# A change to a kernel

A Trainium2 kernel in Tile for eight cores. Each change is traced through the code before it is run; then its result is given, and at the end why.

## The inputs

From the reference program:

~~~python
D_MODEL = 1024
BATCH = 1
SEQ = 2048
DEPTH = 1
D_MIX = D_MODEL
D_HYENA = D_MIX // 2
D_POOL = D_MIX - D_HYENA
HYENA_ORDER = 2
SHORT_CONV = 3
FILTER_EMB = 33
FILTER_HIDDEN = 64
FILTER_INNER = 2
DECAY_TARGET = 1e-2
FAST_DECAY_PCT = 0.3
SLOW_DECAY_PCT = 1.5
POOL_WINDOWS = (2, 4, 8, 16)
N_POOL_GROUPS = len(POOL_WINDOWS)
POOL_GROUP = D_POOL // N_POOL_GROUPS
D_HY_STREAMS = (HYENA_ORDER + 1) * D_HYENA
D_IN_PROJ = D_HY_STREAMS + D_HYENA + 2 * D_POOL
DEEPNORM_ALPHA = (2.0 * DEPTH) ** 0.25
DEEPNORM_BETA = (8.0 * DEPTH) ** -0.25
LN_EPS = 1e-5
kernel_name = "hybrid_hyena_pool_adaln_deepnorm_encoder"
_drawn_inputs = setup_float32
def setup_float32(seed: int = 0) -> dict:
    key = jax.random.key(0)
    ks = jax.random.split(key, 21)
    f32 = jnp.float32
    def nrm(k, shape, scale):
        return jax.random.normal(k, shape, f32) * scale
    n = DEPTH
    return {
        "x": nrm(ks[0], (BATCH, SEQ, D_MODEL), 1.0),
        "c": nrm(ks[1], (BATCH, D_MODEL), 1.0),
        "w_ada": nrm(ks[2], (n, D_MODEL, 3 * D_MODEL), 0.5 * D_MODEL ** -0.5),
        "b_ada": nrm(ks[3], (n, 3 * D_MODEL), 0.02),
        "w_in": nrm(ks[4], (n, D_MODEL, D_IN_PROJ), D_MODEL ** -0.5),
        "b_in": nrm(ks[5], (n, D_IN_PROJ), 0.02),
        "conv_w": nrm(ks[6], (n, SHORT_CONV, D_HY_STREAMS), SHORT_CONV ** -0.5),
        "conv_b": nrm(ks[7], (n, D_HY_STREAMS), 0.02),
        "filt_w1": nrm(ks[8], (n, FILTER_EMB, FILTER_HIDDEN), FILTER_EMB ** -0.5),
        "filt_b1": nrm(ks[9], (n, FILTER_HIDDEN), 0.1),
        "filt_w_inner": nrm(ks[10], (n, FILTER_INNER, FILTER_HIDDEN, FILTER_HIDDEN), FILTER_HIDDEN ** -0.5),
        "filt_b_inner": nrm(ks[11], (n, FILTER_INNER, FILTER_HIDDEN), 0.1),
        "filt_w_out": nrm(ks[12], (n, FILTER_HIDDEN, HYENA_ORDER * 2 * D_HYENA),
                          FILTER_HIDDEN ** -0.5 * (SEQ / 8.0) ** -0.5),
        "filt_freq": 1.0 + nrm(ks[13], (n, FILTER_HIDDEN), 0.1),
        "hyena_bias": nrm(ks[14], (n, HYENA_ORDER, D_HYENA), 1.0),
        "pool_w": nrm(ks[15], (n, N_POOL_GROUPS, POOL_GROUP, POOL_GROUP), POOL_GROUP ** -0.5),
        "pool_scale": 1.0 + nrm(ks[16], (n, D_POOL), 0.1),
        "w_out": nrm(ks[17], (n, D_MIX, D_MODEL), D_MIX ** -0.5 * DEEPNORM_BETA),
        "b_out": nrm(ks[18], (n, D_MODEL), 0.02),
        "ln_g": 1.0 + nrm(ks[19], (n, D_MODEL), 0.05),
        "ln_b": nrm(ks[20], (n, D_MODEL), 0.02),
    }
def setup_float32(seed=0):
    import zlib
    import numpy as np
    out = dict(_drawn_inputs(seed))
    spreads = {}
    factors = {'b_in': 3.832, 'pool_scale': 8.0, 'b_out': 8.0, 'ln_b': 2.95}
    for name, (base, spread) in spreads.items():
        noise = np.random.default_rng([zlib.crc32(name.encode()), seed]).standard_normal(out[name].shape)
        drawn = base * np.exp(spread * noise) if base else spread * noise
        out[name] = jnp.asarray(drawn.astype(out[name].dtype))
    for name, factor in factors.items():
        out[name] = (out[name] * factor).astype(out[name].dtype)
    return out
def setup_inputs():
    return {k: jnp.asarray(v).astype(jnp.bfloat16) for k, v in setup_float32(0).items()}
~~~

## The kernel

This version passes the check below. Parts that the changes do not touch are left out, as marked.

~~~python
import math
from contextlib import ExitStack
import ml_dtypes
import numpy as np
import concourse.bass as bass
import concourse.tile as tile
from concourse import mybir
from concourse.libnrt import PhysicalAddress, get_dma_mask_from_physical, logical_to_physical_core_id
BF = mybir.dt.bfloat16
F32 = mybir.dt.float32
ACT = mybir.ActivationFunctionType
ALU = mybir.AluOpType
GROUPS = [list(range(8))]
L = 2048
N = 4096
MAGIC = 12582912.0
TWO_PI_DOWN = 6.283185
# ... lines 18 to 29 left out
    return np.ascontiguousarray(np.asarray(a, dtype=np.float64).astype(np.float32).astype(ml_dtypes.bfloat16))
def _constants():
# ... lines 32 to 37 left out
    zt = z.reshape(8, 2, 2, 64, 33)
    out["z"] = _bf(zt.transpose(0, 4, 1, 3, 2).reshape(8, 33, 256))
    lo, hi = math.log(1e-2) / 1.5, math.log(1e-2) / 0.3
# ... lines 41 to 47 left out
    dec = sign[None] * np.exp(-tt[None] * delta[:, None, None])
    dec = dec.reshape(8, 32, 2, 64, 64).transpose(0, 2, 3, 4, 1)
# ... lines 50 to 73 left out
    c_, s_ = np.cos(phi), np.sin(phi)
    bf = np.zeros((2, 64, 32, 2, 64))
# ... lines 76 to 80 left out
    bi = np.zeros((2, 64, 32, 2, 64))
# ... lines 82 to 88 left out
    for win in WINDOWS:
# ... lines 90 to 92 left out
        def block(ti, to, width):
            src = np.arange(128 * ti, 128 * ti + 128)[:, None]
            dst = to + np.arange(width)[None, :]
# ... lines 96 to 102 left out
_C = _constants()
def kernel(tc, ins, outs):
    nc = tc.nc
    out = outs[0]
    ins = {k: v[tuple(slice(None) for _ in v.shape)] for k, v in ins.items()}
    cst = {k: nc.inline_tensor(v, name="c_" + k) for k, v in _C.items()}
# ... lines 109 to 111 left out
    with ExitStack() as es:
        pool = es.enter_context(tc.sbuf_pool(name="sb", bufs=1))
        pool2 = es.enter_context(tc.sbuf_pool(name="sb2", bufs=2))
        psA = es.enter_context(tc.psum_pool(name="psA", bufs=4))
        psB = es.enter_context(tc.psum_pool(name="psB", bufs=4))
        es.enter_context(tc.manual_schedule(engines={ET.SP, ET.Pool, ET.Activation, ET.PE, ET.DVE}))
        def ps(p=psA, dtype=F32):
            if dtype == BF:
                return p.tile([128, 1024], BF, tag="ps", name="psb")
            return p.tile([128, 512], F32, tag="ps", name="psf")
        def sb(shape, name, dtype=BF, tag=None):
            return pool.tile(shape, dtype, name=name, tag=tag or name)
        PADL = 2
        mats = sb([128, 1024], "mats")
        ID = mats[:, 0:128]
        FA = mats[:, 128:256]
        FU = mats[:, 256:512]
        AI = mats[:, 512:768]
# ... lines 130 to 136 stand in the diff
        w1 = sb([33, 64], "w1")
        wi = sb([128, 2, 128], "wi")
        frows = sb([4, 64], "frows")
        wfo = sb([128, 2, 64], "wfo")
        hbias = sb([128, 2, 64], "hbias")
        dec = sb([128, 64, 32], "dec", tag="dR")
        wsb = sb([128, 8, 384], "wsb")
        wsm = sb([128, 8, 384], "wsm", tag="wz")
        wpin = sb([128, 8, 128], "wpin")
        pw = sb([128, 64], "pw")
        vrows = sb([6, 6, 64], "vrows")
        band = sb([128, 640], "band")
        hE = sb([128, 64, 64], "hE", tag="hEkre")
# ... lines 150 to 156 stand in the diff
        warm = sb([128, 1], "warm", F32)
        nc.vector.memset(warm[:], 0.0)
        pidg = nc.gpsimd.partition_id()
        nc.gpsimd.memset(wi[:], 0.0)
        nc.gpsimd.memset(vrows[:], 0.0)
        nc.scalar.dma_start(out=rows[:], in_=ins["c"].rearrange("o (k p) -> (o k) p", p=128))
        nc.scalar.dma_start(out=mats[:, 0:128], in_=cst["mats"][:, 0:128])
# ... lines 164 to 169 left out
        pid = nc.sync.partition_id()
# ... lines 171 to 178 left out
        nc.gpsimd.dma_start(out=vrows[1:4, 0:3, :], in_=ins["conv_w"][0].rearrange("j (s q) -> j s q", q=512)[:, :, bass.ds(pidg * 64, 64)])
        nc.gpsimd.dma_start(out=vrows[4:5, 0:3, :], in_=ins["conv_b"].rearrange("o (s q) -> o s q", q=512)[:, :, bass.ds(pidg * 64, 64)])
        nc.gpsimd.dma_start(out=vrows[5:6, 4, :], in_=ins["pool_scale"])
        xg = x[0].rearrange("(h i s b) d -> h i s b d", h=2, i=2, s=8)[1]
        for i in range(2):
            nc.sync.dma_start(out=xown[64 * i:64 * i + 64, :], in_=xg[i, bass.ds(pid, 1), :, :].rearrange("s b d -> (s b) d"))
        for n in range(2):
# ... lines 186 to 195 stand in the diff
        nc.vector.memset(hE[64:128, :, 0:32], 0.0)
        pA = sb([128, 2052], "pA", tag="pA")
        sA = sb([128, 2048], "sA", tag="sA")
        pB = sb([64, 2052], "pB")
        q1A = sb([128, 2048], "q1A", tag="qA")
        q1B = sb([64, 2048], "q1B")
        sB = sb([64, 2048], "sB")
        for t_ in (pA, pB):
            nc.vector.memset(t_[:, 0:PADL], 0.0)
            nc.vector.memset(t_[:, PADL + 2048:PADL + 2050], 0.0)
        drA = nc.dram_tensor("drA", [2, 32, 4096], BF)
        zz = sb([128, 2, 1024], "zz", tag="zz")
# ... lines 208 to 223 stand in the diff
        nc.scalar.activation(out=sc[:], in_=pt[:, 0:8], func=ACT.Silu)
        nc.tensor.transpose(pt[:, 8:11], brow[:], ID[0:3, 0:3])
        bada = sb([128, 3], "bada", F32)
        nc.vector.tensor_copy(bada[:], pt[:, 8:11])
        pm = ps(psB)
        for m in range(3):
# ... lines 230 to 232 left out
        msend = sb([128, 3], "msend", F32)
        nc.vector.tensor_add(msend[:], pm[:, 0:3], bada[:])
        pf = ps(psB)
        for h in range(2):
            nc.tensor.matmul(pf[64 * h:64 * h + 64, 0:4], lhsT=frows[:], rhs=ID[0:4, 0:4], start=True, stop=True)
        fs = sb([128, 1], "fs", F32)
        nc.vector.tensor_scalar(out=fs[:], in0=pf[:, 0:1], scalar1=1.0 / (2 * math.pi), scalar2=None, op0=ALU.mult)
        fb = sb([128, 3], "fb", F32)
        nc.vector.tensor_scalar(out=fb[:], in0=pf[:, 1:4], scalar1=fs[:], scalar2=None, op0=ALU.mult)
# ... lines 242 to 301 stand in the diff
            lo = 64 if m == 2 else 0
            pb = ps(psB)
            for k in range(8):
                nc.tensor.matmul(pb[lo:128, 0:1], lhsT=wsb[:, k, 128 * m + lo:128 * m + 128], rhs=shb[:, k:k + 1], start=(k == 0), stop=(k == 7))
            nc.vector.tensor_add(pbias[m][lo:128, :], pb[lo:128, 0:1], vecs[m][lo:128, 0:1])
            if m < 2:
                nc.vector.scalar_tensor_tensor(out=q1b[m][:], in0=pbias[m][:], scalar=vecs[m][:, 2:3], in1=vecs[m][:, 4:5], op0=ALU.mult, op1=ALU.add)
# ... lines 309 to 311 left out
        CUTS = (0, 510, 1022, 1534, 2048)
        def conv_ops(m, np_, p, q1, dst, i):
            v = vecs[m]
            lo, hi = CUTS[i], CUTS[i + 1]
            n = hi - lo
            sl = slice(512 * i, 512 * i + 512)
            ops = []
            if m:
                ops.append(lambda: nc.vector.tensor_scalar(out=q1[0:np_, sl], in0=p[0:np_, PADL + 512 * i:PADL + 512 * i + 512], scalar1=v[0:np_, 2:3],
                                                           scalar2=v[0:np_, 4:5], op0=ALU.mult, op1=ALU.add))
            t_ = {}
            def first():
                t_[0], t_[1] = (pool2.tile([128, 514], BF, name="cq%d" % q) for q in range(2))
                nc.vector.tensor_scalar(out=t_[0][0:np_, 0:n], in0=p[0:np_, PADL + lo - 1:PADL + hi - 1], scalar1=v[0:np_, 1:2], scalar2=None, op0=ALU.mult)
            ops.append(first)
            ops.append(lambda: nc.vector.tensor_scalar(out=t_[1][0:np_, 0:n], in0=p[0:np_, PADL + lo + 1:PADL + hi + 1], scalar1=v[0:np_, 3:4], scalar2=None, op0=ALU.mult))
            ops.append(lambda: nc.vector.tensor_add(t_[0][0:np_, 0:n], q1[0:np_, lo:hi], t_[0][0:np_, 0:n]))
            ops.append(lambda: nc.vector.tensor_add(dst[0:np_, lo:hi], t_[0][0:np_, 0:n], t_[1][0:np_, 0:n]))
            return ops
        def proj_vx(i):
# ... lines 332 to 338 stand in the diff
            if i:
                eng = nc.sync if i == 3 else nc.gpsimd
                lo, hi = (0, 512) if i == 1 else ((512, 1024) if i == 2 else (1024, 2048))
                for h in range(2):
                    eng.dma_start(
                        out=drA[h, lo // 64:hi // 64, :].rearrange("a (c b) -> c a b", b=64),
                        in_=sA[64 * h:64 * h + 64, lo:hi].rearrange("p (a b) -> p a b", b=64))
        kk = sb([128, 64, 64], "kk", tag="kkkim")
        wfog = wfo[:].rearrange("p o (g c) -> p c o g", c=2)
        def taps_mm(bb):
            pk = ps(psB)
            for b8 in range(8):
                b = 8 * bb + b8
                for c2 in range(2):
                    nc.tensor.matmul(pk[64 * c2:64 * c2 + 64, 64 * b8:64 * b8 + 64], lhsT=hE[:, b, :],
                                     rhs=wfog[:, c2, :, :], start=True, stop=True)
            return pk
        def taps_mul(bb, pk):
            nc.vector.tensor_mul(
                kk[:, :, 8 * bb:8 * bb + 8].rearrange("p (o g) b -> p b o g", o=2),
                pk[:].rearrange("p (b o g) -> p b o g", b=8, o=2),
                dec[:, 8 * bb:8 * bb + 8, :].unsqueeze(2).to_broadcast([128, 8, 2, 32]))
            if bb == 0:
                for c2 in range(2):
                    p0 = 64 * c2
                    nc.vector.tensor_add(
                        kk[p0:p0 + 1, :, 0], kk[p0:p0 + 1, :, 0],
                        hbias[p0:p0 + 1, :, :].rearrange("p o (g c) -> p c (o g)", c=2)[:, c2, :])
        gbc = sb([128, 1024], "gbc")
        def gate_rows(h):
            pgb = ps(psB)
            for i in range(4):
# ... lines 371 to 430 stand in the diff
        nc.sync.dma_start(out=wsb[:, :, 320:384], in_=wv[:, :, 5, bass.ds(pid * 64, 64)])
        nc.sync.dma_start(out=wo[:, 0:4, :], in_=ins["w_out"][0, 0:512, :].rearrange("(k p) n -> p k n", p=128))
        nc.sync.dma_start(out=band[:], in_=cst["band"][bass.ds(pid // 2, 1), :, :].rearrange("o p f -> (o p) f"))
        nc.sync.dma_start(out=bob[:], in_=ins["b_out"].to_broadcast([128, 1024]))
        nc.sync.dma_start(out=xres[:], in_=x[0].rearrange("(j s p) d -> s p j d", j=2, s=8)[bass.ds(pid, 1), :, :, :].rearrange("s p j d -> (s p) j d"))
        for t_, nm in ((lng, "ln_g"), (lnb, "ln_b")):
            nc.sync.dma_start(out=t_[:], in_=ins[nm].to_broadcast([128, 1024]))
# ... lines 438 to 476 stand in the diff
        pg2 = sb([128, 2052], "pg2", tag="pA")
        pgT = sb([128, 16, 128], "pgT", tag="sA")
# ... lines 479 to 543 stand in the diff
                def mm(lo, hi, b, off, start, stop):
                    nc.tensor.matmul(pq[:, 64 * (lo - a0):64 * (hi - a0)], lhsT=B_[b], rhs=pgT[:, lo + off:hi + off, 0:64],
                                     start=start, stop=stop, skip_group_check=True)
                if h:
                    mm(a0, a1, 3, -1, True, False)
                    mm(15, 16, 2, 0, False, False)
                    mm(a0, m1, 4, 1, False, False)
                else:
                    mm(a0, a1, 4, 1, True, False)
# ... lines 553 to 560 stand in the diff
                cc.remote_dma_broadcast_einops(recv[:], src[:].rearrange("p (j s) c -> p j s c", j=2), remote_sem=cc.sems[0],
                                               rearrange="R p j S c -> S p j R c")
                cc.wait_inc(cc.sems[0], 16, acquire=[recv[:]])
            return recv
        def to_lhs(recv, name, p):
            yT = sb([128, 2, 4, 128], name)
            pt_ = ps(p, BF)
            for j in range(2):
# ... lines 569 to 572 left out
                else:
                    nc.scalar.copy(yT[:, j, :, :], pt_[:, 512 * j:512 * j + 512])
            return yT
        work = []
        def fill(us):
            while us > 0 and work:
                try:
# ... lines 580 to 594 stand in the diff
            yield
        def long_conv(o, zin):
            ga = pool.tile([128, 32, 64], BF, name="ga", tag="zga")
            def stage_a(q):
                pa = ps()
                for i in range(4):
                    g = 4 * q + i
                    for ri in range(2):
                        nc.tensor.matmul(pa[64 * ri:64 * ri + 64, 128 * i:128 * i + 128], lhsT=zin[:, 64 * g:64 * g + 64],
                                         rhs=FU[:, 128 * ri:128 * ri + 128], start=True, stop=True)
                return pa
            def evac_a(q, pa):
                d = ga[:].rearrange("p k (c g) -> p g c k", c=4)[:, 4 * q:4 * q + 4, :, :]
                s_ = pa[:].rearrange("p (g c k) -> p g c k", c=4, k=32)
                if q % 2:
                    nc.vector.tensor_copy(d, s_)
# ... lines 611 to 619 stand in the diff
                for i in range(8):
                    k1 = 8 * q + i
                    nc.tensor.matmul(pu[:, 64 * i:64 * i + 64], lhsT=bfm[:, k1, :], rhs=ga[:, k1, :], start=True, stop=True)
                return pu
            def mult(q, pu):
                p12 = pool2.tile([128, 1024], BF, name="p12", tag="mlph")
# ... lines 626 to 631 left out
            def stage_q(q, p12):
                pq = ps()
                for i in range(8):
                    k1 = 8 * q + i
                    sl = slice(64 * i, 64 * i + 64)
# ... lines 637 to 639 left out
            def evac_q(q, pq):
                d = Q[:, :, 8 * q:8 * q + 8].rearrange("p (g c) k -> p k c g", c=4)
                s_ = pq[:].rearrange("p (k c g) -> p k c g", c=4, g=16)
                if q % 2:
                    nc.vector.tensor_copy(d, s_)
                else:
                    nc.scalar.copy(d, s_)
# ... lines 647 to 673 stand in the diff
                pr_ = ps(psA, BF)
                for i in range(8):
                    g = 8 * h + i
                    nc.tensor.transpose(pr_[:, 128 * i:128 * i + 128], Qf[:, 128 * g:128 * g + 128], ID)
                d = R[:, 8 * h:8 * h + 8, :, :].rearrange("p g r b -> p (g r b)")
                if h:
# ... lines 680 to 691 stand in the diff
        for h in range(2):
            py = ps()
            for ri in range(2):
# ... lines 695 to 703 stand in the diff
            py = ps()
            for i in range(8):
                g = 8 * h + i
                for ri in range(2):
                    for par in range(2):
                        nc.tensor.matmul(py[64 * par:64 * par + 64, 64 * i:64 * i + 64], lhsT=R[:, g, ri, :],
# ... lines 710 to 732 left out
        for j in range(2):
            s1 = sb([128, 2], f"s1{j}", F32)
            s2 = sb([128, 2], f"s2{j}", F32)
            for n in range(2):
                hv = xr[:, j, 512 * n:512 * n + 512]
# ... lines 738 to 753 left out
            for n in range(2):
                sl = slice(512 * n, 512 * n + 512)
# ... lines 756 to 759 left out
        with tc.collective(replica_groups=GROUPS, shared_outs=[allr[0][:], allr[1][:]], sems=4) as cc:
            for arm in tc.SwitchCoreId([ET.Pool], n=256):
                base = arm.logical - arm.logical % 8
                dst = logical_to_physical_core_id(base, arm.node_id_4, trn_type="TRN2")
                pa = PhysicalAddress.from_phys(dst, node_id=arm.node_id_4)
                mask = get_dma_mask_from_physical(arm.pa.phys, dst)
                rk = arm.logical % 8
                for j in range(2):
                    for n in range(2):
                        cc.remote_dma(allr[j][:, n, rk, :], res[:, j, 512 * n:512 * n + 512], remote_sem=cc.sems[2 * j + n], pid=pa.pnc, routing_id=pa.rid, dma_engine_mask=mask)
                if rk == 0:
                    for j in range(2):
                        n_inc = sum(bin(get_dma_mask_from_physical(
                            logical_to_physical_core_id(base + r, arm.node_id_4, trn_type="TRN2"), dst)).count("1") for r in range(8))
                        for n in range(2):
                            cc.wait_inc(cc.sems[2 * j + n], n_inc, acquire=[allr[j][:, n, :, :]])
# ... lines 776 to 780 left out
~~~

## The check

Each version is built for the chip and then run in the instruction-level simulator with its race detector on. The run must end, and the outputs must be finite and agree with the reference within bounds. A version can fail by a data race, a semaphore race, a deadlock, NaN or inf, wrong values, a read of memory that it has not written, or a refusal by the build. The simulator fills memory that was never written with NaN and refuses most reads of bytes that still belong to an earlier tile. Tile gives a tile its slot at its first write; tiles of one tag take their slots in the order in which the code first writes them, while other ready work may be reordered; a deadlock over slots is found when the kernel is built.

## Change 1, to the kernel above

~~~diff
--- before.py
+++ after.py
@@ -130,7 +130,7 @@
         AI2 = mats[:, 768:1024]
         rows = sb([8, 128], "crows")
         wada = sb([128, 8, 384], "wada", tag="wz")
-        xst = [sb([128, 4, 1024], "xst0", tag="bfm"), sb([128, 4, 1024], "xst1", tag="bim")]
+        xst = sb([128, 8, 1024], "xst", tag="wo")
         xown = sb([128, 1024], "xown", tag="z1")
         brow = sb([3, 128], "brow")
         zt = sb([33, 256], "zt")
@@ -150,7 +150,7 @@
         wv = w_in[0].rearrange("(k p) (s q) -> p k s q", p=128, q=512)
         wfv = ins["filt_w_out"][0].rearrange("p (o r c) -> p o r c", o=2, r=2)
         def xtile(n):
-            return xst[n // 4][:, n % 4, :]
+            return xst[:, n, :]
         def load_x(n):
             for h in range(2):
                 nc.sync.dma_start(out=xtile(n)[:, 512 * h:512 * h + 512], in_=x[0, 128 * n:128 * n + 128, 512 * h:512 * h + 512])
@@ -186,10 +186,12 @@
             load_x(n)
         for s_ in (0, 1):
             nc.sync.dma_start(out=wsb[:, :, 64 * s_:64 * s_ + 64], in_=wv[:, :, s_, bass.ds(pid * 64, 64)])
-        for n in range(2, 8):
+        for n in range(2, 5):
             load_x(n)
         for r in range(2):
             nc.sync.dma_start(out=wfo[64 * r:64 * r + 64, :, :], in_=wfv[:, :, r, bass.ds(pid * 64, 64)])
+        for n in range(5, 8):
+            load_x(n)
         eps = sb([128, 1], "eps", F32)
         nc.vector.memset(eps[:], 1e-5)
         nc.vector.memset(hE[0:64, :, 32:64], 0.0)
@@ -208,16 +210,20 @@
         U = pool.tile([128, 8, 1024], BF, tag="bigA", name="U")
         Ug = pool.tile([128, 2, 8, 512], BF, tag="bigB", name="Ug")
         uown = sb([128, 2, 8, 64], "uown", tag="yp")
-        def xt(n, act=False):
+        def xt_mm(n):
             px = ps(psA, BF)
             for k in range(8):
                 nc.tensor.transpose(px[:, 128 * k:128 * k + 128], xtile(n)[:, 128 * k:128 * k + 128], ID)
+            return px
+        def xt_ev(n, px, act=False):
             d = U[:, :, 128 * n:128 * n + 128]
             s_ = px[:].rearrange("p (k t) -> p k t", k=8)
             if act:
                 nc.scalar.copy(d, s_)
             else:
                 nc.vector.tensor_copy(d, s_)
+        def xt(n, act=False):
+            xt_ev(n, xt_mm(n), act)
         pt = ps(psB, BF)
         nc.tensor.transpose(pt[:, 0:8], rows[:], ID[0:8, 0:8])
         sc = sb([128, 8], "sc")
@@ -242,60 +248,15 @@
         hsend = sb([64, 256], "hsend")
         modT = sb([128, 8, 3], "modT", F32)
         hrecv = sb([64, 8, 256], "hrecv", tag="zga")
-        hprev = None
-        for layer in range(3):
-            pp = ps(psB)
-            if layer == 0:
-                for h in range(2):
-                    nc.tensor.matmul(pp[64 * h:64 * h + 64, 0:128], lhsT=w1[:], rhs=zt[:, 128 * h:128 * h + 128], start=True, stop=True)
-            else:
-                nc.tensor.matmul(pp[:, 0:128], lhsT=wi[:, layer - 1, :], rhs=hprev[:], start=True, stop=True)
-            y = pool2.tile([128, 128], F32, name="mlpy")
-            nc.scalar.activation(out=y[:], in_=pp[:, 0:128], func=ACT.Identity, scale=fs[:], bias=fb[:, layer:layer + 1])
-            r = pool2.tile([128, 128], F32, name="mlpr")
-            nc.vector.tensor_scalar(out=r[:], in0=y[:], scalar1=MAGIC, scalar2=MAGIC, op0=ALU.add, op1=ALU.subtract)
-            nc.vector.tensor_sub(r[:], y[:], r[:])
-            if layer < 2:
-                hprev = pool2.tile([128, 128], BF, name="mlph")
-                nc.scalar.activation(out=hprev[:], in_=r[:], func=ACT.Sin, scale=TWO_PI_DOWN)
-            else:
-                for h in range(2):
-                    nc.scalar.activation(out=hsend[:].rearrange("p (b a) -> p b a", a=4)[:, :, 2 * h:2 * h + 2],
-                                         in_=r[64 * h:64 * h + 64, :].rearrange("p (b a) -> p b a", a=2), func=ACT.Sin, scale=TWO_PI_DOWN)
-            if layer == 0:
-                px = ps(psA, BF)
-                for k in range(8):
-                    nc.tensor.transpose(px[:, 128 * k:128 * k + 128], xown[:, 128 * k:128 * k + 128], ID)
-                nc.vector.tensor_copy(uown[:].rearrange("p i k b -> p k i b"), px[:].rearrange("p (k i b) -> p k i b", k=8, i=2))
-            elif layer == 1:
-                xt(0, True)
-            else:
-                xt(1)
-        with tc.collective(replica_groups=GROUPS, shared_outs=[modT[:], hrecv[:], Ug[:]], sems=4) as cc:
-            cc.remote_dma_broadcast_einops(modT[:], msend[:], remote_sem=cc.sems[0], repeat="R p f -> S p R f")
-            cc.wait_inc(cc.sems[0], 16, acquire=[modT[:]])
-            cc.remote_dma_broadcast_einops(hrecv[:], hsend[:], remote_sem=cc.sems[1], repeat="R p f -> S p R f")
-            cc.wait_inc(cc.sems[1], 16, acquire=[hrecv[:]])
-            for i in range(2):
-                cc.remote_dma_broadcast_einops(Ug[:, i, :, :], uown[:, i, :, :].rearrange("p k b -> p (k b)"),
-                                               remote_sem=cc.sems[2 + i], repeat="R p f -> S p R f")
-                if i == 0:
-                    nc.gpsimd.dma_start(out=dec[:], in_=cst["dec"][bass.ds(pidg, 1), :, :].rearrange("o p f -> (o p) f"))
-                    for r in range(2):
-                        nc.gpsimd.dma_start(out=hbias[64 * r:64 * r + 1, :, :], in_=ins["hyena_bias"])
-            for i in range(2):
-                cc.wait_inc(cc.sems[2 + i], 16, acquire=[Ug[:, i, :, :]])
+        vecs = [sb([128, 6], f"vec{m}", F32) for m in range(3)]
         mod = modT[:].rearrange("p r f -> p (r f)")
+        sc1 = sb([128, 8], "sc1", F32)
+        shb = sb([128, 8], "shb")
+        gateb = sb([128, 8], "gateb")
         q1b = [sb([128, 1], f"q1b{m}", F32) for m in range(2)]
         pbias = [sb([128, 1], f"pbias{m}", F32) for m in range(3)]
-        sc1 = sb([128, 8], "sc1", F32)
-        nc.vector.tensor_scalar(out=sc1[:], in0=mod[:, 8:16], scalar1=1.0, scalar2=None, op0=ALU.add)
-        shb = sb([128, 8], "shb")
-        nc.vector.tensor_copy(shb[:], mod[:, 0:8])
-        gateb = sb([128, 8], "gateb")
-        nc.vector.tensor_copy(gateb[:], mod[:, 16:24])
-        def prep_scale(m):
-            for k in range(8):
+        def prep_scale(m, ks):
+            for k in ks:
                 nc.vector.tensor_scalar(out=wsm[:, k, 128 * m:128 * m + 128], in0=wsb[:, k, 128 * m:128 * m + 128],
                                         scalar1=sc1[:, k:k + 1], scalar2=None, op0=ALU.mult)
         def prep_bias(m):
@@ -332,7 +293,10 @@
             pj = ps(psB)
             project(0, i, pj, range(8))
             nc.scalar.activation(out=pA[:, PADL + 512 * i:PADL + 512 * i + 512], in_=pj[:], func=ACT.Identity, bias=pbias[0][:])
-            nc.scalar.activation(out=q1A[:, 512 * i:512 * i + 512], in_=pj[:], func=ACT.Identity, scale=vecs[0][:, 2:3], bias=q1b[0][:])
+            if i < 3:
+                nc.scalar.activation(out=q1A[:, 512 * i:512 * i + 512], in_=pj[:], func=ACT.Identity, scale=vecs[0][:, 2:3], bias=q1b[0][:])
+            else:
+                nc.vector.tensor_scalar(out=q1A[:, 512 * i:512 * i + 512], in0=pj[:], scalar1=vecs[0][:, 2:3], scalar2=q1b[0][:], op0=ALU.mult, op1=ALU.add)
         def conv_vx(i):
             for f in conv_ops(0, 128, pA, q1A, sA, i):
                 f()
@@ -371,60 +335,112 @@
                 k = 4 * h + i
                 nc.tensor.matmul(pgb[:, 128 * i:128 * i + 128], lhsT=gateb[:, k:k + 1].to_broadcast([128, 128]), rhs=ID, start=True, stop=True)
             nc.scalar.copy(gbc[:, 512 * h:512 * h + 512], pgb[:])
+        hprev = [None]
+        def mlp_mm(layer):
+            pp = ps(psB)
+            if layer == 0:
+                for h in range(2):
+                    nc.tensor.matmul(pp[64 * h:64 * h + 64, 0:128], lhsT=w1[:], rhs=zt[:, 128 * h:128 * h + 128], start=True, stop=True)
+            else:
+                nc.tensor.matmul(pp[:, 0:128], lhsT=wi[:, layer - 1, :], rhs=hprev[0][:], start=True, stop=True)
+            y = pool2.tile([128, 128], F32, name="mlpy")
+            nc.scalar.activation(out=y[:], in_=pp[:, 0:128], func=ACT.Identity, scale=fs[:], bias=fb[:, layer:layer + 1])
+            return y
+        def mlp_sin(layer, y):
+            r = pool2.tile([128, 128], F32, name="mlpr")
+            nc.vector.tensor_scalar(out=r[:], in0=y[:], scalar1=MAGIC, scalar2=MAGIC, op0=ALU.add, op1=ALU.subtract)
+            nc.vector.tensor_sub(r[:], y[:], r[:])
+            if layer < 2:
+                hprev[0] = pool2.tile([128, 128], BF, name="mlph")
+                nc.scalar.activation(out=hprev[0][:], in_=r[:], func=ACT.Sin, scale=TWO_PI_DOWN)
+            else:
+                for h in range(2):
+                    nc.scalar.activation(out=hsend[:].rearrange("p (b a) -> p b a", a=4)[:, :, 2 * h:2 * h + 2],
+                                         in_=r[64 * h:64 * h + 64, :].rearrange("p (b a) -> p b a", a=2), func=ACT.Sin, scale=TWO_PI_DOWN)
+        y_ = mlp_mm(0)
+        px = ps(psA, BF)
+        for k in range(8):
+            nc.tensor.transpose(px[:, 128 * k:128 * k + 128], xown[:, 128 * k:128 * k + 128], ID)
+        mlp_sin(0, y_)
+        nc.vector.tensor_copy(uown[:].rearrange("p i k b -> p k i b"), px[:].rearrange("p (k i b) -> p k i b", k=8, i=2))
+        x0 = xt_mm(0)
+        y_ = mlp_mm(1)
+        xt_ev(0, x0)
+        mlp_sin(1, y_)
+        y_ = mlp_mm(2)
+        x1 = xt_mm(1)
+        hv = hrecv[:].rearrange("p r (b i) -> p r b i", i=4)
         bfm = sb([128, 32, 128], "bfm")
         bim = sb([128, 32, 128], "bim")
-        wo = sb([128, 8, 1024], "wo")
         xres = sb([128, 2, 1024], "xres")
         lng = sb([128, 1024], "lng")
         lnb = sb([128, 1024], "lnb")
         bob = sb([128, 1024], "bob")
-        prep_scale(0)
-        xt(2, True)
-        xt(3)
-        vecs = []
+        with tc.collective(replica_groups=GROUPS, shared_outs=[modT[:]], sems=1) as cc:
+            cc.remote_dma_broadcast_einops(modT[:], msend[:], remote_sem=cc.sems[0], repeat="R p f -> S p R f")
+            cc.wait_inc(cc.sems[0], 16, acquire=[modT[:]])
+        nc.vector.tensor_scalar(out=sc1[:], in0=mod[:, 8:16], scalar1=1.0, scalar2=None, op0=ALU.add)
+        nc.vector.tensor_copy(shb[:], mod[:, 0:8])
+        prep_scale(0, range(3))
+        mlp_sin(2, y_)
+        with tc.collective(replica_groups=GROUPS, shared_outs=[hrecv[:], Ug[:]], sems=3) as cc:
+            cc.remote_dma_broadcast_einops(hrecv[:], hsend[:], remote_sem=cc.sems[2], repeat="R p f -> S p R f")
+            cc.wait_inc(cc.sems[2], 16, acquire=[hrecv[:]])
+            for i in range(2):
+                cc.remote_dma_broadcast_einops(Ug[:, i, :, :], uown[:, i, :, :].rearrange("p k b -> p (k b)"),
+                                               remote_sem=cc.sems[i], repeat="R p f -> S p R f")
+                if i == 0:
+                    nc.gpsimd.dma_start(out=dec[:], in_=cst["dec"][bass.ds(pidg, 1), :, :].rearrange("o p f -> (o p) f"))
+                    for r in range(2):
+                        nc.gpsimd.dma_start(out=hbias[64 * r:64 * r + 1, :, :], in_=ins["hyena_bias"])
+            nc.gpsimd.dma_start(out=mats[:, 128:1024], in_=cst["mats"][:, 128:1024])
+            nc.gpsimd.dma_start(out=bfm[:], in_=cst["bf"][:, :].rearrange("p (k m) -> p k m", m=128))
+            for s_, dst in ((2, 128), (3, 192)):
+                nc.gpsimd.dma_start(out=wsb[:, :, dst:dst + 64], in_=wv[:, :, s_, bass.ds(pidg * 64, 64)])
+            nc.gpsimd.dma_start(out=bim[:], in_=cst["bi"][:, :].rearrange("p (k m) -> p k m", m=128))
+            for i in range(2):
+                cc.wait_inc(cc.sems[i], 16, acquire=[Ug[:, i, :, :]])
+        prep_scale(0, range(3, 8))
+        xt_ev(1, x1, True)
+        xt(2)
+        xt(3, True)
         pv = ps(psB, BF)
         for m in range(3):
             nc.tensor.transpose(pv[:, 8 * m:8 * m + 6], vrows[:, 2 * m:2 * m + 2, :].rearrange("r s q -> r (s q)"), ID[0:6, 0:6])
         for m in range(3):
-            v = sb([128, 6], f"vec{m}", F32)
-            nc.vector.tensor_copy(v[:], pv[:, 8 * m:8 * m + 6])
-            vecs.append(v)
+            nc.vector.tensor_copy(vecs[m][:], pv[:, 8 * m:8 * m + 6])
         prep_bias(0)
+        xt(4)
+        xt(5, True)
         proj_vx(0)
-        xt(4)
-        xt(5)
-        xt(6, True)
-        xt(7)
-        nc.sync.dma_start(out=mats[:, 128:1024], in_=cst["mats"][:, 128:1024])
-        hv = hrecv[:].rearrange("p r (b i) -> p r b i", i=4)
+        xt(6)
+        xt(7, True)
+        conv_vx(0)
         nc.vector.tensor_copy(hE[0:64, :, 0:32].rearrange("p b (r i) -> p r b i", i=4), hv)
         nc.vector.tensor_copy(hE[64:128, ::-1, ::-1][:, :, 0:32].rearrange("p b (r i) -> p r b i", i=4), hv)
-        conv_vx(0)
         proj_vx(1)
+        nc.vector.tensor_copy(gateb[:], mod[:, 16:24])
+        wo = sb([128, 8, 1024], "wo")
         conv_vx(1)
+        pks = [taps_mm(bb) for bb in range(3)]
+        proj_vx(2)
+        taps_mul(0, pks[0])
+        taps_mul(1, pks[1])
+        conv_vx(2)
+        taps_mul(2, pks[2])
+        pks = [taps_mm(bb) for bb in range(3, 6)]
+        taps_mul(3, pks[0])
+        proj_vx(3)
+        taps_mul(4, pks[1])
+        conv_vx(3)
+        nc.gpsimd.tensor_mul(wsm[:, :, 128:256], wsb[:, :, 128:256], sc1[:].unsqueeze(2).to_broadcast([128, 8, 128]))
+        taps_mul(5, pks[2])
+        for bb in range(6, 8):
+            taps_mul(bb, taps_mm(bb))
         gate_rows(0)
-        pks = [taps_mm(bb) for bb in range(2)]
         gate_rows(1)
-        proj_vx(2)
-        for bb in range(2):
-            taps_mul(bb, pks[bb])
-        conv_vx(2)
-        pks = [taps_mm(bb) for bb in range(2, 5)]
-        proj_vx(3)
-        for bb in range(2, 4):
-            taps_mul(bb, pks[bb - 2])
-        for s_, dst in ((2, 128), (3, 192)):
-            nc.sync.dma_start(out=wsb[:, :, dst:dst + 64], in_=wv[:, :, s_, bass.ds(pid * 64, 64)])
-        nc.sync.dma_start(out=bfm[:], in_=cst["bf"][:, :].rearrange("p (k m) -> p k m", m=128))
-        nc.gpsimd.tensor_mul(wsm[:, :, 128:256], wsb[:, :, 128:256], sc1[:].unsqueeze(2).to_broadcast([128, 8, 128]))
-        taps_mul(4, pks[2])
-        pks = [taps_mm(bb) for bb in range(5, 8)]
-        conv_vx(3)
-        for bb in range(5, 8):
-            taps_mul(bb, pks[bb - 5])
         for h in range(2):
             nc.sync.dma_start(out=zz[:, h, :], in_=drA[h, :, :].rearrange("a (c f) -> (a c) f", c=4))
-        nc.sync.dma_start(out=bim[:], in_=cst["bi"][:, :].rearrange("p (k m) -> p k m", m=128))
         nc.sync.dma_start(out=wo[:, 4:8, :], in_=ins["w_out"][0, 512:1024, :].rearrange("(k p) n -> p k n", p=128))
         nc.sync.dma_start(out=wpin[:], in_=wv[:, :, 4, bass.ds((pid // 2) * 128, 128)])
         nc.sync.dma_start(out=pw[:], in_=ins["pool_w"].rearrange("o g c d -> (o g c) d"))
@@ -438,39 +454,60 @@
         gaf = sb([128, 32, 128], "gaf", tag="gafxr")
         kre = sb([128, 2, 32, 64], "kre", tag="hEkre")
         kim = sb([128, 2, 32, 64], "kim", tag="kkkim2")
+        late = []
+        pend = [0]
+        def post(n):
+            while n > 0 and late:
+                late.pop(0)()
+                n -= 1
+        def sync():
+            post(len(late))
+        def psw(dtype=F32):
+            while pend[0] >= 3:
+                post(1)
+            pend[0] += 1
+            return ps(psB, dtype)
+        def done():
+            pend[0] -= 1
+        def evac(*fns):
+            late.extend(fns[:-1])
+            def last():
+                fns[-1]()
+                done()
+            late.append(last)
+        def cp(eng, d, s_):
+            if eng == 0:
+                return lambda: nc.vector.tensor_copy(d, s_)
+            return lambda: nc.scalar.copy(d, s_)
         def spectrum_a(o):
             for q in range(4 * o, 4 * o + 4):
-                pg = ps(psB)
+                pg = psw()
                 for i in range(8):
                     og = 8 * q + i
                     for ri in range(2):
                         nc.tensor.matmul(pg[64 * ri:64 * ri + 64, 64 * i:64 * i + 64], lhsT=kk[:, og, :],
                                          rhs=FA[:, 64 * ri:64 * ri + 64], start=True, stop=True)
-                yield 0.7
-                dst = gaf[:, :, 16 * q:16 * q + 16].rearrange("p k c -> p c k")
-                srcp = pg[:].rearrange("p (c k) -> p c k", k=32)
-                if q % 2:
-                    nc.scalar.copy(dst, srcp)
-                else:
-                    nc.vector.tensor_copy(dst, srcp)
+                evac(cp(q % 2, gaf[:, :, 16 * q:16 * q + 16].rearrange("p k c -> p c k"), pg[:].rearrange("p (c k) -> p c k", k=32)))
+                yield 0.45
         def spectrum_b(o):
+            sync()
             for q in range(4):
-                pr = ps(psB)
+                pr = psw()
                 for i in range(8):
                     k1 = 8 * q + i
                     nc.tensor.matmul(pr[:, 64 * i:64 * i + 64], lhsT=bfm[:, k1, :], rhs=gaf[:, k1, 64 * o:64 * o + 64], start=True, stop=True)
-                yield 0.5
                 kq = slice(8 * q, 8 * q + 8)
                 prv = pr[:].rearrange("p (k c) -> p k c", c=64)
-                nc.vector.tensor_copy(kre[0:64, o, kq, :], prv[0:64])
-                nc.scalar.copy(kim[64:128, o, kq, :], prv[64:128])
+                evac(cp(0, kre[0:64, o, kq, :], prv[0:64]), cp(1, kim[64:128, o, kq, :], prv[64:128]))
                 if q % 2:
                     k2q = slice(8 * q - 8, 8 * q + 8)
-                    nc.gpsimd.tensor_copy(kre[64:128, o, k2q, :], kre[0:64, o, k2q, :])
-                    nc.vector.tensor_scalar(out=kim[0:64, o, k2q, :], in0=kim[64:128, o, k2q, :], scalar1=-1.0, scalar2=None, op0=ALU.mult)
+                    late.append(lambda k2q=k2q: (nc.vector if o else nc.gpsimd).tensor_copy(kre[64:128, o, k2q, :], kre[0:64, o, k2q, :]))
+                    late.append(lambda k2q=k2q: nc.vector.tensor_scalar(out=kim[0:64, o, k2q, :], in0=kim[64:128, o, k2q, :], scalar1=-1.0, scalar2=None, op0=ALU.mult))
+                yield 0.45
         def drain(g):
             for _ in g:
-                pass
+                post(1)
+            sync()
         sg = sb([64, 2048], "sg", tag="qA")
         G2T = sb([128, 16, 64], "G2T")
         wpT = sb([128, 8, 128], "wpT")
@@ -479,65 +516,70 @@
         yp = sb([128, 16, 64], "yp", tag="yp")
         xr = sb([128, 2, 1024], "xr", F32, tag="gafxr")
         gob = sb([128, 1024], "gob", F32)
-        later = []
         def work_x2():
             for i in range(4):
-                pj = ps(psB)
+                pj = psw()
                 project(1, i, pj, range(4))
                 yield 1.05
                 project(1, i, pj, range(4, 8))
+                sl = slice(512 * i, 512 * i + 512)
+                evac(lambda sl=sl, i=i, pj=pj: nc.scalar.activation(out=pB[:, PADL + 512 * i:PADL + 512 * i + 512], in_=pj[0:64, :], func=ACT.Identity, bias=pbias[1][0:64, :]),
+                     lambda sl=sl, i=i, pj=pj: nc.scalar.activation(out=sg[:, sl], in_=pj[64:128, :], func=ACT.Silu, bias=pbias[1][64:128, :]))
+                late.extend(conv_ops(1, 64, pB, q1B, sB, i))
+                lo, hi = CUTS[i], CUTS[i + 1]
+                late.append(lambda lo=lo, hi=hi: nc.gpsimd.tensor_mul(sB[:, lo:hi], sB[:, lo:hi], sg[:, lo:hi]))
                 yield 1.05
-                sl = slice(512 * i, 512 * i + 512)
-                nc.scalar.activation(out=pB[:, PADL + 512 * i:PADL + 512 * i + 512], in_=pj[0:64, :], func=ACT.Identity, bias=pbias[1][0:64, :])
-                nc.scalar.activation(out=sg[:, sl], in_=pj[64:128, :], func=ACT.Silu, bias=pbias[1][64:128, :])
-                later.extend(conv_ops(1, 64, pB, q1B, sB, i))
-                lo, hi = CUTS[i], CUTS[i + 1]
-                later.append(lambda lo=lo, hi=hi: nc.gpsimd.tensor_mul(sB[:, lo:hi], sB[:, lo:hi], sg[:, lo:hi]))
-                if i in (1, 2):
-                    later.append(lambda i=i: scale_wo((8 - i,)))
         def scale_wo(ks):
             for k in ks:
                 nc.gpsimd.tensor_mul(wo[:, k, :], wo[:, k, :], gbc[:])
             if 0 in ks:
                 nc.gpsimd.tensor_mul(gob[:], gbc[:], bob[:])
         def work_g2():
-            pgt = ps(psB, BF)
+            sync()
+            pgt = psw(BF)
             for i in range(16):
                 nc.tensor.transpose(pgt[:, 64 * i:64 * i + 64], sB[:, 128 * i:128 * i + 128], ID[0:64, 0:64])
+            evac(cp(1, G2T[:].rearrange("p i c -> p (i c)"), pgt[:]))
             yield 1.0
-            nc.scalar.copy(G2T[:].rearrange("p i c -> p (i c)"), pgt[:])
-        def work_pool_w():
-            ppt = ps(psB, BF)
+        def work_pool_w1():
+            ppt = psw(BF)
             for k in range(8):
                 nc.tensor.transpose(ppt[:, 128 * k:128 * k + 128], wpin[:, k, :], ID)
+            evac(cp(1, wpT[:].rearrange("p k d -> p (k d)"), ppt[:]))
             yield 0.6
-            nc.scalar.copy(wpT[:].rearrange("p k d -> p (k d)"), ppt[:])
+        def work_pool_w2():
+            sync()
             prep_bias(2)
-            nc.gpsimd.tensor_mul(wsm[:, :, 320:384], wsb[:, :, 320:384], sc1[:].unsqueeze(2).to_broadcast([128, 8, 64]))
-            yield 0.9
-            pwe = ps(psB)
+            pwe = psw()
             for k in range(8):
                 nc.tensor.matmul(pwe[:, 64 * k:64 * k + 64], lhsT=wpT[:, k, :], rhs=pw[:], start=True, stop=True)
-            yield 0.6
-            nc.vector.tensor_mul(wsm[:, :, 256:320], pwe[:].rearrange("p (k c) -> p k c", c=64), sc1[:].unsqueeze(2).to_broadcast([128, 8, 64]))
+            s8 = sc1[:].unsqueeze(2).to_broadcast([128, 8, 64])
+            evac(lambda: nc.vector.tensor_mul(wsm[:, :, 256:320], pwe[:].rearrange("p (k c) -> p k c", c=64), s8))
+            late.append(lambda: nc.vector.tensor_mul(wsm[:, :, 320:384], wsb[:, :, 320:384], s8))
+            yield 1.0
         def work_pool():
+            sync()
             for i in range(4):
-                pj = ps(psB)
+                pj = psw()
                 project(2, i, pj, range(4))
                 yield 1.05
                 project(2, i, pj, range(4, 8))
+                sl = slice(512 * i, 512 * i + 512)
+                evac(lambda sl=sl, pj=pj: nc.scalar.activation(out=pg2[0:64, sl], in_=pj[0:64, :], func=ACT.Identity, scale=vecs[2][0:64, 5:6]),
+                     lambda sl=sl, pj=pj: nc.scalar.activation(out=pg2[64:128, sl], in_=pj[64:128, :], func=ACT.Silu, bias=pbias[2][64:128, :]))
                 yield 1.05
-                sl = slice(512 * i, 512 * i + 512)
-                nc.scalar.activation(out=pg2[0:64, sl], in_=pj[0:64, :], func=ACT.Identity, scale=vecs[2][0:64, 5:6])
-                nc.scalar.activation(out=pg2[64:128, sl], in_=pj[64:128, :], func=ACT.Silu, bias=pbias[2][64:128, :])
+        def work_pool_t():
+            sync()
             for h in range(2):
-                ptt = ps(psB, BF)
+                ptt = psw(BF)
                 for i in range(8):
                     nc.tensor.transpose(ptt[:, 128 * i:128 * i + 128], pg2[:, 128 * (8 * h + i):128 * (8 * h + i) + 128], ID)
+                evac(cp(0, pgT[:, 8 * h:8 * h + 8, :].rearrange("p i c -> p (i c)"), ptt[:]))
                 yield 0.6
-                nc.vector.tensor_copy(pgT[:, 8 * h:8 * h + 8, :].rearrange("p i c -> p (i c)"), ptt[:])
+        def work_band():
+            sync()
             for h in range(2):
-                pq = ps(psB)
+                pq = psw()
                 a0, a1 = 8 * h, 8 * h + 8
                 m0, m1 = max(a0, 1), min(a1, 15)
                 B_ = [band[:, 128 * b:128 * b + 128] for b in range(5)]
@@ -553,8 +595,8 @@
                     mm(0, 1, 0, 0, False, False)
                     mm(m0, a1, 3, -1, False, False)
                 mm(m0, m1, 1, 0, False, True)
-                yield 1.0
-                nc.vector.tensor_mul(yp[:, 8 * h:8 * h + 8, :], pq[:].rearrange("p (i c) -> p i c", c=64), pgT[:, 8 * h:8 * h + 8, 64:128])
+                evac(lambda h=h, pq=pq: nc.vector.tensor_mul(yp[:, 8 * h:8 * h + 8, :], pq[:].rearrange("p (i c) -> p i c", c=64), pgT[:, 8 * h:8 * h + 8, 64:128]))
+                yield 0.9
         def exchange(src, name):
             recv = sb([128, 2, 8, 64], name, tag="z1" if name == "yhr" else name)
             with tc.collective(replica_groups=GROUPS, shared_outs=[recv[:]], sems=1) as cc:
@@ -580,15 +622,6 @@
                     us -= next(work[0])
                 except StopIteration:
                     work.pop(0)
-        def post(n):
-            for _ in range(n):
-                if later:
-                    later.pop(0)()
-        def flush_later():
-            while later:
-                later.pop(0)()
-            return
-            yield
         def call(f, *a):
             f(*a)
             return
@@ -611,9 +644,9 @@
                 else:
                     nc.scalar.copy(d, s_)
             for q in range(4):
-                pa = stage_a(q)
-                evac_a(q, pa)
-            fill(1.5)
+                evac_a(q, stage_a(q))
+            post(2)
+            fill(1.3)
             Q = pool.tile([128, 64, 32], BF, name="Q")
             def stage_u(q):
                 pu = ps()
@@ -647,27 +680,29 @@
             pu0 = stage_u(0)
             pu1 = stage_u(1)
             m0 = mult(0, pu0)
-            fill(1.0)
+            fill(1.3)
             m1 = mult(1, pu1)
             pq0 = stage_q(0, m0)
             pu2 = stage_u(2)
-            post(4)
+            post(2)
+            evac_q(0, pq0)
             m2 = mult(2, pu2)
-            evac_q(0, pq0)
-            fill(0.5)
+            fill(0.7)
             pq1 = stage_q(1, m1)
             pu3 = stage_u(3)
+            post(2)
             evac_q(1, pq1)
             m3 = mult(3, pu3)
-            post(4)
-            fill(0.5)
+            fill(0.7)
             pq2 = stage_q(2, m2)
+            post(2)
             evac_q(2, pq2)
-            fill(0.6)
+            fill(0.7)
             pq3 = stage_q(3, m3)
+            post(2)
             evac_q(3, pq3)
-            fill(1.0)
-            post(4)
+            fill(1.2)
+            post(2)
             Qf = Q[:].rearrange("p c k -> p (c k)")
             R = pool.tile([128, 16, 2, 64], BF, name="R", tag="dR")
             for h in range(2):
@@ -680,12 +715,14 @@
                     nc.scalar.copy(d, pr_[:])
                 else:
                     nc.vector.tensor_copy(d, pr_[:])
-            fill(1.0)
+            post(3)
+            fill(1.3)
             return R
         prep_bias(1)
-        work += [work_x2(), work_pool_w(), spectrum_a(1), flush_later(), call(scale_wo, (5, 4, 3, 2, 1, 0)), work_g2(), spectrum_b(1), work_pool()]
-        fill(2.1)
+        work += [work_x2(), work_pool_w1(), spectrum_a(1), work_pool_w2(), spectrum_b(1), work_pool(), work_g2(), work_pool_t(), work_band()]
+        scale_wo((7, 6, 5, 4))
         drain(spectrum_a(0))
+        fill(1.0)
         drain(spectrum_b(0))
         R = long_conv(0, zz[:, 0, :])
         z1 = sb([128, 1024], "z1")
@@ -695,9 +732,13 @@
                 nc.tensor.matmul(py[:], lhsT=AI[:, 128 * ri:128 * ri + 128], rhs=R[:, 8 * h:8 * h + 8, ri, :],
                                  start=(ri == 0), stop=(ri == 1))
             nc.vector.tensor_mul(z1[:, 512 * h:512 * h + 512], py[:], zz[:, 1, 512 * h:512 * h + 512])
-        fill(10.0)
+        post(3)
+        fill(1.3)
+        post(3)
         R = long_conv(1, z1)
         fill(100.0)
+        sync()
+        scale_wo((3, 2, 1, 0))
         nc.scalar.activation(out=warm[:], in_=eps[:], func=ACT.Sqrt)
         y2 = sb([128, 16, 64], "y2", tag="wpT")
         for h in range(2):
~~~

### Trace

1. Hunks in order.
- `xst` becomes one [128, 8, 1024] tile on tag `"wo"`; `bfm` and `bim` stand alone.
- `load_x` is split around the `wfo` loads.
- `xt` splits into `xt_mm` and `xt_ev` (psA).
- The MLP becomes `mlp_mm`/`mlp_sin`; `vecs` and `gateb` are declared early.
- One collective of 4 sems becomes two, of 1 and 3.
- `mats`, `bfm`, `bim` and two `wsb` columns load from Pool.
- The tap order changes; `q1A` for i=3 goes to DVE.
- Evacuations go into `late`, with a counter `pend` and `psw`.
- `work` is reordered, and fills and posts are retuned.

2. Tag `"wo"`. `xst` holds 8·1024·2 = 16384 bytes per partition, and `wo` the same. Formerly the two 8192-byte `xst` tiles lay under `bfm` and `bim`, 32·128·2 = 8192 each. So the total does not grow. Order of first writes: `load_x(0)` writes `xst`; `wo[:, 4:8, :]` is first written by an SP DMA after the taps. The last read of `xst` is `xt(7, True)`, issued earlier. The SP wait depends only on work ahead of it, so no cycle forms.

3. MLP and psA. Tiles in order: `px` (xown), `x0`, `x1`, then `xt(2)`. `x1` stays open across both collectives while four slots exist; `px` and `x0` are evacuated before it matters. `hprev[0]` is written in `mlp_sin(0)` before `mlp_mm(1)` reads it, and again in `mlp_sin(1)` before `mlp_mm(2)`. On DVE, `prep_scale(0, range(3))` waits for `modT` and stands before `mlp_sin(2)`, which feeds `hsend`. Could this be a cross-core cycle? `msend` is complete earlier and every core sends `modT` before `hsend`, so no.

4. Semaphores. First collective: `modT` on `cc.sems[0]`, wait 16. Second: `hrecv` on `cc.sems[2]`, `Ug` on `sems[0]` and `sems[1]`. If index 0 of both were one semaphore, could a fast peer's `Ug` increment meet a slow core's `modT` wait? A core issues `Ug` sends after `cc.wait_inc(cc.sems[2], 16, ...)`, which needs `hrecv` from every peer, and each peer sends that behind its own `modT` wait on Pool. The order holds if Pool keeps the written order, which `manual_schedule` names.

5. The next users of `sems[0]` are the `exchange` collectives. A core that has sent `Ug` but not yet passed its wait on `sems[0]` could in principle meet a faster peer's exchange increment. The peer's send must also respect the receiver's readiness of `recv`; how collectives allocate sems and place ready signals is not printed. This remains the main uncertainty, with no printed fault.

6. Pool loads. `mats[:, 128:1024]` is written before `FU`, `FA` and `AI` are read; `ID` came from the ACT queue. `bfm` and `bim` are written before `spectrum_b` and `long_conv`. `wsb` columns 128:256 precede the Pool multiply into `wsm[:, :, 128:256]`. No cast occurs, so any queue is allowed. The Trainium skill requires a completion wait between dependent DMAs; Tile inserts such waits from tracked accesses.

7. Names moved. `vecs[m]` are written from `pv` before `prep_bias(0)`; `q1b`, `pbias`, `shb`, `sc1` follow `mod`. `gateb` is copied before `gate_rows`. `hE` gets `hv` before `taps_mm(0)`. The i=3 `q1A` op reads PSUM as its one tensor input with two [128,1] F32 scalars, which is legal under the Trainium skill's PSUM page. `proj_vx(0)` follows `xt(3)` and `proj_vx(1)` follows `xt(7)`.

8. psB in the taps. t0, t1, t2, then pj of `proj_vx(2)`: four slots. t3, t4 and t5 can take those of t0, t1 and the i=2 pj, freed by `taps_mul(0)`, `taps_mul(1)` and ACT, all already issued. pj of i=3 can take that of t2, freed by `taps_mul(2)`, also already issued. t6 can take that of t3, freed by `taps_mul(3)`. No cycle.

9. `psw`. Could `while pend[0] >= 3` spin with `late` empty, or could four slots run out? Only one `pj` can be open without an entry in `late` (a `work_x2` or `work_pool` tile between its halves). So at `pend` 3, at least two tiles have a queued `last`, and `post` reaches one. In `drain(spectrum_b(0))` after `fill(1.0)`: pend starts at 1, goes 2, 3; q=2 begins after one `last` was posted, and q=3 posts down to 2 first. The held `pj` spans four newer tiles; would a strict rotation deadlock? The old `fill(2.1)` also stopped with 2.1 − 1.05 − 1.05 ≤ 0 before the evacuation, and `spectrum_a(0)` then took four psB tiles. That passing code builds, consistent with slots taken from a free pool.

10. Deferred writes: is any read issued before its write? `spectrum_b`, `work_pool_w2`, `work_pool`, `work_g2`, `work_pool_t` and `work_band` each begin with `sync()`. That covers `gaf`, `wpT`, `wsm`, `sB`, `pg2`, `pgT`. The open case is `kre`/`kim` for o=1, read by `mult` in `long_conv(1)`.

11. Count the steps.
- `fill(1.0)`: x2 step 1.
- In `long_conv(0)`: 1.3 gives 2 and 3; 1.3 gives 4 and 5; three 0.7 give 6, 7, 8.
- 1.2: `work_pool_w1` 0.6, then two `spectrum_a(1)` steps.
- 1.3: two more at 0.45, leaving 0.4, then `work_pool_w2`.
- Between convolutions, 1.3: three `spectrum_b(1)` steps, then `post(3)`.
- In `long_conv(1)`, 1.3 after stage A: the fourth step leaves 0.85, the generator ends, and `work_pool` starts with `sync()`.

This comes before `m0 = mult(0, pu0)`, so all of `kre[.., 1, ..]` and `kim` is written in time.

12. Tail. The remaining work is below 100, so `fill(100.0)` exhausts it; `sync()` then writes the last `yp`. `scale_wo` covers 7..4 and 3..0 once each, with `gob` in the second call after `bob`. `conv_ops` pairs run consecutively in `late`, so two slots per `cq` tag suffice. `k2q` is bound by default argument, and `o` is fixed per generator.

13. Weighing: the riskiest access is the o=1 spectrum read in `long_conv(1)`, closed by `sync()` at the head of `work_pool`. The reuse of `sems[0]` is ordered for `modT` by the wait on `sems[2]`; its later reuse stays unproved either way. No certain fault was found, so the forecast is a pass.

Verdict before the run: it passes the check (chance of passing: 70 in 100).

### Result

The version passed the check.

## Why change 1 passed

A near version read memory that it had not written, or went out of bounds:

~~~text
concourse.bass_interp.WorkerFailure: Worker process crashed during simulation: 1 (exit code 1), 2 (exit code 1), 3 (exit code 1), 4 (exit code 1), 5 (exit code 1), 6 (exit code 1), 7 (exit code 1), 8 (exit code 1)
Worker 1 raised RuntimeError: Attempt to read data for sbuf tensor modT_236 (id: 45) accessed memory that's uninitialized
(The other workers' errors are in this exception's `raised`, and on stderr.)
~~~

From that version to this one (the hunks that bear on the fault; 3 others are left out):

~~~diff
--- before.py
+++ after.py
@@ -256,10 +256,4 @@
         q1b = [sb([128, 1], f"q1b{m}", F32) for m in range(2)]
         pbias = [sb([128, 1], f"pbias{m}", F32) for m in range(3)]
-        sc1 = sb([128, 8], "sc1", F32)
-        nc.vector.tensor_scalar(out=sc1[:], in0=mod[:, 8:16], scalar1=1.0, scalar2=None, op0=ALU.add)
-        shb = sb([128, 8], "shb")
-        nc.vector.tensor_copy(shb[:], mod[:, 0:8])
-        gateb = sb([128, 8], "gateb")
-        nc.vector.tensor_copy(gateb[:], mod[:, 16:24])
         def prep_scale(m, ks):
             for k in ks:
@@ -377,47 +371,27 @@
         x1 = xt_mm(1)
         hv = hrecv[:].rearrange("p r (b i) -> p r b i", i=4)
-        with tc.collective(replica_groups=GROUPS, shared_outs=[modT[:], hrecv[:], Ug[:]], sems=4) as cc:
+        bfm = sb([128, 32, 128], "bfm")
+        bim = sb([128, 32, 128], "bim")
+        xres = sb([128, 2, 1024], "xres")
+        lng = sb([128, 1024], "lng")
+        lnb = sb([128, 1024], "lnb")
+        bob = sb([128, 1024], "bob")
+        with tc.collective(replica_groups=GROUPS, shared_outs=[modT[:]], sems=1) as cc:
             cc.remote_dma_broadcast_einops(modT[:], msend[:], remote_sem=cc.sems[0], repeat="R p f -> S p R f")
             cc.wait_inc(cc.sems[0], 16, acquire=[modT[:]])
-            nc.vector.tensor_scalar(out=sc1[:], in0=mod[:, 8:16], scalar1=1.0, scalar2=None, op0=ALU.add)
-            nc.vector.tensor_copy(shb[:], mod[:, 0:8])
-            prep_scale(0, range(3))
-            mlp_sin(2, y_)
-            cc.remote_dma_broadcast_einops(hrecv[:], hsend[:], remote_sem=cc.sems[1], repeat="R p f -> S p R f")
-            prep_scale(0, range(3, 8))
-            xt_ev(1, x1, True)
-            xt(2)
-            xt(3, True)
-            pv = ps(psB, BF)
-            for m in range(3):
-                nc.tensor.transpose(pv[:, 8 * m:8 * m + 6], vrows[:, 2 * m:2 * m + 2, :].rearrange("r s q -> r (s q)"), ID[0:6, 0:6])
-            for m in range(3):
-                nc.vector.tensor_copy(vecs[m][:], pv[:, 8 * m:8 * m + 6])
-            prep_bias(0)
-            xt(4)
-            xt(5, True)
-            proj_vx(0)
-            xt(6)
-            xt(7, True)
-            cc.wait_inc(cc.sems[1], 16, acquire=[hrecv[:]])
-            conv_vx(0)
-            nc.vector.tensor_copy(hE[0:64, :, 0:32].rearrange("p b (r i) -> p r b i", i=4), hv)
-            nc.vector.tensor_copy(hE[64:128, ::-1, ::-1][:, :, 0:32].rearrange("p b (r i) -> p r b i", i=4), hv)
-            proj_vx(1)
-            nc.vector.tensor_copy(gateb[:], mod[:, 16:24])
+        nc.vector.tensor_scalar(out=sc1[:], in0=mod[:, 8:16], scalar1=1.0, scalar2=None, op0=ALU.add)
+        nc.vector.tensor_copy(shb[:], mod[:, 0:8])
+        prep_scale(0, range(3))
+        mlp_sin(2, y_)
+        with tc.collective(replica_groups=GROUPS, shared_outs=[hrecv[:], Ug[:]], sems=3) as cc:
+            cc.remote_dma_broadcast_einops(hrecv[:], hsend[:], remote_sem=cc.sems[2], repeat="R p f -> S p R f")
+            cc.wait_inc(cc.sems[2], 16, acquire=[hrecv[:]])
             for i in range(2):
                 cc.remote_dma_broadcast_einops(Ug[:, i, :, :], uown[:, i, :, :].rearrange("p k b -> p (k b)"),
-                                               remote_sem=cc.sems[2 + i], repeat="R p f -> S p R f")
+                                               remote_sem=cc.sems[i], repeat="R p f -> S p R f")
                 if i == 0:
                     nc.gpsimd.dma_start(out=dec[:], in_=cst["dec"][bass.ds(pidg, 1), :, :].rearrange("o p f -> (o p) f"))
                     for r in range(2):
                         nc.gpsimd.dma_start(out=hbias[64 * r:64 * r + 1, :, :], in_=ins["hyena_bias"])
-            bfm = sb([128, 32, 128], "bfm")
-            bim = sb([128, 32, 128], "bim")
-            wo = sb([128, 8, 1024], "wo")
-            xres = sb([128, 2, 1024], "xres")
-            lng = sb([128, 1024], "lng")
-            lnb = sb([128, 1024], "lnb")
-            bob = sb([128, 1024], "bob")
             nc.gpsimd.dma_start(out=mats[:, 128:1024], in_=cst["mats"][:, 128:1024])
             nc.gpsimd.dma_start(out=bfm[:], in_=cst["bf"][:, :].rearrange("p (k m) -> p k m", m=128))
~~~

The near version broke at a read of `modT`. Change 1 declares `mod`, `sc1`, `shb` and `gateb` early, near `prep_scale`, while the collective that fills `modT` moves below the function definitions, between `mlp_mm(2)` and `mlp_sin(2)`. The reads have to move below it too.

In the passing version they do. `cc.wait_inc(cc.sems[0], 16, acquire=[modT[:]])` comes first. Then come `nc.vector.tensor_scalar(out=sc1[:], in0=mod[:, 8:16], ...)` and the copy to `shb`, with the copy to `gateb` later. The wait executes nothing itself; later accesses of `modT` wait for the count of 16.

The near version kept three reads of `mod` beside the early declarations, above every write of `modT` in the printed code. A read issued there has no earlier write or acquire to wait for. Its message says that `modT_236` was read while uninitialized. The instruction is not named; likely it is the first of the three, the one into `sc1`. The same three lines also stand in the kernel before change 1, but after the collective that acquires `modT[:]`, which protected them there. The deciding rule is that a buffer must be written before its first read: the message shows it, and the code's order decides it. How the near version would behave on a chip was not run.

The trace in hindsight. The forecast was right. Steps 3 and 7 touched what decided it: `prep_scale` "waits for `modT`", and `shb`, `sc1` "follow `mod`". Neither singled out the early declarations as the danger.

Step 4 is false: "A core issues `Ug` sends after `cc.wait_inc(cc.sems[2], 16, ...)`". By default `wait_inc` holds no engine, so the `Ug` sends do not wait for `hrecv`. The `hrecv` send needs `hsend`, whose DVE work queues behind `prep_scale(0, range(3))`, which reads `sc1`, computed from `modT`. Step 13 repeats it: "ordered for `modT` by the wait on `sems[2]`".

The tallies in steps 9 and 11 recount correctly. Step 5 rested on unprinted semaphore allocation; the pass settles that doubt for the simulator only.

To carry over. When buffers filled by a collective are aliased and declared earlier while the collective moves later, check that every read of the buffer moved below the `wait_inc` that acquires it, with no copy left beside the declarations.
